# A change to a kernel

A Trainium2 kernel in Tile. Each change is traced through the code before it is run; then its result is given, and at the end why.

## The inputs

From the reference program:

~~~python
D_MODEL = 1024
BATCH = 1
SEQ = 1024
DEPTH = 2
CHUNK = 64
Q_BLOCK = 128
N_MIXERS = 2
N_A_LAYERS = (DEPTH + 1) // 2
N_B_LAYERS = DEPTH // 2
FOX_HEADS = 16
FOX_HEAD_DIM = D_MODEL // FOX_HEADS
GLA_HEADS = 4
GLA_DK = D_MODEL // 2
GLA_DV = D_MODEL
GLA_HK = GLA_DK // GLA_HEADS
GLA_HV = GLA_DV // GLA_HEADS
GLA_RANK = 16
GLA_TAU = 16.0
FFN_HIDDEN = int(math.ceil(8 * D_MODEL / 3 / 256) * 256)
N_MOD = 6
EPS = 1e-6
kernel_name = "fox_gla_adaln_hybrid_trunk"
_drawn_inputs = setup_inputs
def setup_inputs(seed: int = 0) -> dict:
    key = jax.random.key(seed)
    ks = jax.random.split(key, 20)
    f32 = jnp.float32
    def nrm(k, shape, fan_in, mult=1.0):
        return jax.random.normal(k, shape, f32) * (mult * fan_in ** -0.5)
    D = D_MODEL
    fox_cols = 3 * D + FOX_HEADS
    gla_cols = 2 * GLA_DK + 2 * GLA_DV + GLA_RANK
    return {
        "x": jax.random.normal(ks[0], (BATCH, SEQ, D), f32),
        "c": jax.random.normal(ks[1], (BATCH, D), f32),
        "ada_w": nrm(ks[2], (DEPTH, D, N_MOD * D), D, 0.5),
        "ada_b": 0.01 * jax.random.normal(ks[3], (DEPTH, N_MOD * D), f32),
        "norm1_g": 1.0 + 0.02 * jax.random.normal(ks[4], (DEPTH, D), f32),
        "norm2_g": 1.0 + 0.02 * jax.random.normal(ks[5], (DEPTH, D), f32),
        "ffn_w_in": nrm(ks[6], (DEPTH, D, 2 * FFN_HIDDEN), D),
        "ffn_w_out": nrm(ks[7], (DEPTH, FFN_HIDDEN, D), FFN_HIDDEN),
        "fox_w_in": nrm(ks[8], (N_A_LAYERS, D, fox_cols), D),
        "fox_b_f": jax.random.uniform(ks[9], (N_A_LAYERS, FOX_HEADS), f32, 1.0, 4.0),
        "fox_w_out": nrm(ks[10], (N_A_LAYERS, D, D), D),
        "gla_w_in": nrm(ks[11], (N_B_LAYERS, D, gla_cols), D),
        "gla_w_a2": nrm(ks[12], (N_B_LAYERS, GLA_RANK, GLA_DK), GLA_RANK),
        "gla_b_a": 0.1 * jax.random.normal(ks[13], (N_B_LAYERS, GLA_DK), f32),
        "gla_g_o": 1.0 + 0.02 * jax.random.normal(ks[14], (N_B_LAYERS, GLA_DV), f32),
        "gla_w_out": nrm(ks[15], (N_B_LAYERS, GLA_DV, D), GLA_DV),
        "final_g": 1.0 + 0.02 * jax.random.normal(ks[16], (D,), f32),
    }
def setup_inputs(seed=0):
    import zlib
    import numpy as np
    out = dict(_drawn_inputs(seed))
    spreads = {}
    factors = {'ada_b': 3.433,
     'norm1_g': 6.463,
     'norm2_g': 6.647,
     'gla_b_a': 5.56,
     'gla_g_o': 8.0,
     'final_g': 2.865}
    for name, (base, spread) in spreads.items():
        noise = np.random.default_rng([zlib.crc32(name.encode()), seed]).standard_normal(out[name].shape)
        drawn = base * np.exp(spread * noise) if base else spread * noise
        out[name] = __import__('jax').numpy.asarray(drawn.astype(out[name].dtype))
    for name, factor in factors.items():
        out[name] = (out[name] * factor).astype(out[name].dtype)
    return out
~~~

## The kernel

This version passes the check below. Parts that the changes do not touch are left out, as marked.

~~~python
from collections import deque
from contextlib import ExitStack, contextmanager
import concourse.bass as bass
import concourse.tile as tile
from concourse import mybir
from concourse._compat import with_exitstack
from concourse.masks import make_identity
F32 = mybir.dt.float32
FR = mybir.dt.float32r
BF16 = mybir.dt.bfloat16
I32 = mybir.dt.int32
AF = mybir.ActivationFunctionType
ALU = mybir.AluOpType
P = 128
S = 1024
# ... lines 16 to 22 left out
NB = S // (2 * CH)
EPS = 1e-6
NSLOT = 54
class Ring:
# ... lines 27 to 30 left out
    def __call__(self, shape, dtype, name):
        s = self.q.popleft()
        self.q.append(s)
# ... lines 34 to 39 left out
def trunk(ctx, tc, x, c, ada_w, ada_b, norm1_g, norm2_g, ffn_w_in, ffn_w_out,
# ... lines 41 to 46 left out
    big = ctx.enter_context(tc.tile_pool(name="big", bufs=1))
# ... lines 48 to 50 left out
    def ps_rings(*counts):
        r, i = [], 0
        for n in counts:
            r.append(Ring(psp, [f"b{j}" for j in range(i, i + n)]))
# ... lines 55 to 63 left out
    class Views:
        def __init__(self, slots, n, shape, nm, dtype=F32):
            self.v = []
            for s in slots:
                t = big.tile([P, n] + shape, dtype, tag=s, name=f"{nm}_{s}")
# ... lines 69 to 85 left out
    ENG = {"P": mybir.EngineType.PE, "D": mybir.EngineType.DVE, "A": mybir.EngineType.Activation,
           "G": mybir.EngineType.Pool, "S": mybir.EngineType.SP}
    def in_order(n):
        last = {}
        for i in nc.cur_bb.bb.instructions[n:]:
            for e, t in ENG.items():
# ... lines 92 to 96 left out
    def weave(a, ta, b, tb, lags=None):
# ... lines 98 to 101 left out
        while a_on or b_on:
            n = len(bb)
            if a_on and (not b_on or ca * tb <= cb * ta):
# ... lines 105 to 107 left out
                for e, h in hist.items():
                    new = [i for i in bb[n:] if i.engine == ENG[e]]
                    h.append(new[-1] if new else h[-1] if h else None)
            else:
# ... lines 112 to 114 left out
                for e, h in hist.items():
# ... lines 116 to 143 left out
    def enter_ffn():
        sl = list(ws.q)
        opr_["r"], opr_["sg"] = Ring(big, sl[:6]), sl[6:]
# ... lines 147 to 151 left out
        opr_["x"] = Views(list(wr.q), 2, [HALF], "xv").v
    def enter_out():
        sl = list(ws.q)
        opr_["r"], opr_["sg"] = Ring(big, sl[2:]), sl[:2]
        opr_["n"] = [0, 0]
        opr_["x"] = Views(list(wr.q), 2, [HALF], "xv").v
        opr_["a"] = opr_["x"] + Views(sl[:2], 2, [HALF], "wa").v
# ... lines 159 to 167 left out
    def leave_ffn():
        if opr_:
            ws.q = deque(opr_["sg"] + list(opr_["r"].q))
            opr_.clear()
    def load_w(src, name, ws=ws, later=False):
        srcs = src if isinstance(src, tuple) else (src,)
        kk, m = srcs[0].shape[0] // P, sum(s_.shape[1] for s_ in srcs)
        raw = wr([P, kk, m], F32, name)
        c0 = 0
        for s_ in srcs:
            nc.sync.dma_start(raw[:, :, c0:c0 + s_.shape[1]], s_.rearrange("(k p) m -> p k m", p=P))
            c0 += s_.shape[1]
        leave_ffn()
        w = Pair(ws([P, kk, m], FR, name + "h"), ws([P, kk, m], FR, name + "l"))
# ... lines 182 to 201 left out
    def behind_one(e, at):
# ... lines 203 to 205 left out
        for i in bb[n:]:
            if i.engine == ENG[e]:
                tc.add_manual_dep(i, at.name, mybir.DependencyInfo(
                    mybir.DependencyClass.NoSync, mybir.DependencyReason.DATA), reason="order")
    @contextmanager
    def behind_all():
# ... lines 212 to 214 left out
        for i in bb[n:]:
            for e, at in split_after.items():
                if i.engine == ENG[e]:
                    tc.add_manual_dep(i, at.name, mybir.DependencyInfo(
                        mybir.DependencyClass.NoSync, mybir.DependencyReason.DATA), reason="order")
    def load_w16(src, name, ws=ws, later=False):
        raw = wr([P, 8, 16], F32, name)
        nc.sync.dma_start(raw, src.rearrange("(k p) m -> p k m", p=P))
        w = ws([P, 8, P], FR, name)
# ... lines 224 to 237 left out
    class Weights:
# ... lines 239 to 242 left out
        def next(self):
            while self.loads and len(self.got) < self.depth:
                f, *a = self.loads.popleft()
                self.got.append(f(*a))
            return self.got.popleft()
# ... lines 248 to 252 left out
        cs = hsl(hf)
# ... lines 254 to 273 left out
    take = lambda n: [fr.popleft() for _ in range(n)]
# ... lines 275 to 286 left out
    bank = lambda i, shape, nm: psp.tile(shape, F32, tag=f"b{i}", name=nm)
# ... lines 288 to 391 left out
    def ada_steps(l, j, acc, raw_of, nt, ahead):
        steps, got = deque(range(32 // nt)), deque()
        def load():
            if not steps:
                return
            n = steps.popleft()
            raw = raw_of([P, nt * 256], F32, f"ada{l}{j}{n}").rearrange("p (t c) -> p t c", t=nt)
            ada_load(raw, l, j, n, nt)
            got.append(raw)
        for _ in range(ahead):
            load()
        for n in range(32 // nt):
# ... lines 404 to 406 left out
            raw = got.popleft()
# ... lines 408 to 422 left out
    class Pace:
        def __init__(self):
            self.q = deque()
            self.at = 0.0
        def __call__(self, t):
            self.at += t
            while self.q and self.at >= 0:
                w = next(self.q[0], None)
                if w is None:
                    self.q.popleft()
                else:
                    self.at -= w
            if not self.q:
                self.at = 0.0
# ... lines 437 to 440 left out
    def ada1_queue(js, acc, raws_):
        r = Cycle(raws_)
        for j in js:
            ada1.q.append(ada_steps(1, j, acc, r, 2, len(raws_) - 1))
# ... lines 445 to 451 left out
    def new_h(nm):
        return [Pair(big.tile([P, S], FR, tag=H_SL[2 * k], name=f"{nm}h{k}"),
                     big.tile([P, S], FR, tag=H_SL[2 * k + 1], name=f"{nm}l{k}")) for k in range(8)]
# ... lines 455 to 462 left out
        cs = slice(4 * hf, 4 * hf + 4)
# ... lines 464 to 504 left out
    xT_d = tc.dram_tile([8, P, S], F32, name="xT_d")
# ... lines 506 to 524 left out
    def h_rb():
# ... lines 526 to 528 left out
        rbs.append(rb)
    def rb_copy():
        t = big.tile([P, HALF], F32, tag=rb_sl, name="rbs")
        nc.scalar.copy(t, rbs[0])
        rbs.append(t)
# ... lines 534 to 550 left out
    def first_acc(hf):
        return [(w, bank(3 * hf + i, [P, HALF], f"{nm}s{hf}"))
                for i, (nm, w) in enumerate((("f", wf), ("q", wq0), ("k", wk0)))]
# ... lines 554 to 569 left out
    def rms_cols(ss, nm, psr, n=4):
        ss.sums(psr)
        sp = ss.sp
        sp_ins.append(last_ins())
        rs = sm.tile([P, n], F32, tag="rs", name=f"rs{nm}")
        nc.vector.tensor_scalar(rs, sp, 1.0 / D, EPS, op0=ALU.mult, op1=ALU.add)
        nc.gpsimd.tensor_tensor(rs, rs, mhalf[:, 0:n], op=ALU.pow)
        root_ins.update(D=last_of("D"), G=last_of("G"))
        return rs
    def rms_rows(ss, nm, psr):
        return rms_spread(rms_cols(ss, nm, psr), nm, psr)
    def rms_spread(rs, nm, psr):
        rb = psr([P, HALF], F32, f"rb{nm}")
        for t in range(4):
            nc.tensor.matmul(rb[:, psl(t)], rs[:, t:t + 1].to_broadcast([P, P]), ident, start=True, stop=True)
        rb_ins.append(last_ins())
        return rb
    def norm_half(xs, ss, hs, l, hf, psr, tmp, rest=None):
        rb = rms_rows(ss, f"{l}0{hf}", psr)
        gates = [(SPM, sp_ins[-1]), (RBM, last_ins())]
        cs = hsl(hf)
# ... lines 591 to 593 left out
                nc.scalar.activation(hi, y, AF.Identity, bias=mcol(l, 0, k))
                nc.vector.scalar_tensor_tensor(lo, y, mcol(l, 0, k), hi.bitcast(F32),
                                               op0=ALU.add, op1=ALU.subtract)
            else:
                nc.scalar.activation(y, y, AF.Identity, scale=acol(l, 0, k), bias=mcol(l, 0, k))
                nc.scalar.copy(hi, y)
                nc.gpsimd.tensor_sub(lo, y, hi.bitcast(F32))
        for k in range(8):
            y = tmp()
            if k % 2 == 0:
                nc.vector.scalar_tensor_tensor(y, xs[k][:, cs], acol(l, 0, k), rb, op0=ALU.mult, op1=ALU.mult)
            else:
                nc.vector.tensor_mul(y, xs[k][:, cs], rb)
            if rest is not None and k > 4:
                rest.append(lambda k=k, y=y: parts(k, y))
            else:
                parts(k, y)
        return gates
    class SumSq:
        def __init__(self, v, hf, late, one=True):
            w = slice(256 * (hf % 2), 256 * (hf % 2) + 256) if hf > 1 else slice(0, HALF)
            self.v = [v[i][:, w] for i in ((1, 3, 2, 5, 7, 6, 3, 4) if hf else range(8))]
            self.late = late
            self.n, self.done = (2 if hf > 1 else 4), 0
            self.roots = [self.v[0]] + ([] if one else self.v[6:] if hf > 1 else self.v[6:7])
        def sums(self, psr, upto=None):
            if not self.done:
                self.sp = psr([P, self.n], F32, "sp")
            upto = len(self.roots) if upto is None else upto
            for i in range(self.done, upto):
                for t in range(self.n):
                    nc.tensor.matmul(self.sp[:, t:t + 1], self.roots[i][:, psl(t)], ones, start=i == 0 and t == 0,
                                     stop=i == len(self.roots) - 1 and t == self.n - 1)
                if i < len(self.roots) - 1:
                    self.ahead = last_ins()
            self.done = upto
        def __call__(self, m, xk):
            v = self.v
            nc.scalar.activation(v[m], xk, AF.Square)
            if self.late == 0:
                if 0 < m < 9 - len(self.roots):
                    nc.vector.tensor_add(v[0], v[0], v[m])
                return
            if m > 4 and self.late == LATE1:
                if m == 5:
                    nc.vector.tensor_add(v[4], v[4], v[5])
                    nc.vector.tensor_add(v[0], v[0], v[4])
                elif len(self.roots) == 1:
                    nc.vector.tensor_add(v[0], v[0], v[m])
                elif m == 7:
                    nc.vector.tensor_add(v[6], v[6], v[7])
                return
            d = 1
            while m & d:
                (nc.gpsimd if d == 1 and m < 4 else nc.vector).tensor_add(v[m - 2 * d + 1], v[m - 2 * d + 1], v[m - d + 1])
                d *= 2
    class SumFew(SumSq):
        def __init__(self, v, hf):
            w = slice(256 * (hf % 2), 256 * (hf % 2) + 256) if hf > 1 else slice(0, HALF)
            a = [v[i][:, w] for i in ((1, 2, 3, 0) if hf else range(4))]
            self.v = [a[0]] + [a[1 + i % 3] for i in range(7)]
            self.n, self.done = (2 if hf > 1 else 4), 0
            self.roots = [a[0]] + {0: [], 1: [self.v[6]], 2: [], 3: self.v[6:]}[hf]
        def __call__(self, m, xk):
            v = self.v
            nc.scalar.activation(v[m], xk, AF.Square)
            if 0 < m < 8 - (0 if len(self.roots) == 1 else 2):
                nc.vector.tensor_add(v[0], v[0], v[m])
            elif m == 7 and len(self.roots) == 2:
                nc.vector.tensor_add(v[6], v[6], v[7])
    fr = deque(fl)
    vring = Ring(big, take(8))
    qk_free = deque(take(8) + s1_sl)
    qk_all = list(qk_free)
    cumr = Ring(big, take(2))
    lpr = Ring(big, take(3))
    ptr = Ring(big, take(4))
    otr = Ring(big, take(2))
    assert not fr
    sr, tr, orr, pj = ps_rings(2, 3, 1, 2)
# ... lines 674 to 690 stand in the diff
        nc.scalar.mul(QA[0:64, cs], ps[0:64, :], SC)
        nc.scalar.mul(QB[64:128, cs], ps[64:128, :], SC)
        nc.vector.scalar_tensor_tensor(QA[64:128, cs], ps[0:64, :], SC, QA[0:64, cs].bitcast(F32),
                                       op0=ALU.mult, op1=ALU.subtract)
        nc.vector.scalar_tensor_tensor(QB[0:64, cs], ps[64:128, :], SC, QB[64:128, cs].bitcast(F32),
                                       op0=ALU.mult, op1=ALU.subtract)
# ... lines 697 to 704 stand in the diff
        nc.scalar.copy(KB[0:64, cs], ps[64:128, :])
        nc.vector.tensor_sub(KLA[0:64, cs], ps[0:64, :], KA[0:64, cs].bitcast(F32))
        nc.vector.tensor_sub(KLB[64:128, cs], ps[64:128, :], KB[64:128, cs].bitcast(F32))
    def w_loads(wmat, lo, w=P):
        return [(load_w, wmat[:, lo:lo + w], f"w{lo}_")]
    def v_loads(wmat, lo):
        return [(load_w, wmat[psl(k0, 4), lo:lo + 256], f"wv{lo}_{k0}") for k0 in (0, 4)]
    def out_loads(wmat, k0, kc):
        mw = 1024 // kc
        return [(load_w, wmat[psl(k0, kc), m0:m0 + mw], f"wo{k0}_{m0}") for m0 in range(0, D, mw)]
    NPR = NFH // 2
    ODS = (3, 4, 4)
    OD, OC = ODS[0], len(ODS)
    OAT = [sum(ODS[:c_]) for c_ in range(OC)]
    def is_raw(nm_, i):
        return nm_ in ("T3", "T4")
    GROUPS = [(kind, i) for i in range(NPR) for kind in (0, 1)]
    OGROUPS = [(2 + c_, i) for c_ in range(OC) for i in range(4)]
    def op_tile(shape, nm):
        return opr_["r"]([P, 2] + shape, FR, nm)
    def as_pair(t):
        return Pair(t[:, 0], t[:, 1])
    def depth(gr):
        return 4 if gr[0] < 2 else ODS[gr[0] - 2]
    def op_raw(l, gr, abs_, ring=0):
        if not opr_:
            enter_ffn()
        n = depth(gr)
        c0 = (gr[0] * FH if gr[0] < 2 else 0) + gr[1] * 2 * P
        k0 = 0 if gr[0] < 2 else 2 * OAT[gr[0] - 2]
        w = (ffn_w_in if gr[0] < 2 else ffn_w_out)[l]
        for ab in abs_:
            r = raw_view(ring)[:, 0:n * P].rearrange("p (k m) -> p k m", k=n)
            c1 = c0 + ab[0] * P
            if gr[0] < 2:
                src = w[psl(k0 + n * ab[1], n), c1:c1 + P].rearrange("(k p) m -> p k m", p=P)
            else:
                src = w[psl(k0, 2 * n), c1:c1 + P].rearrange("(k h p) m -> h p k m", h=2, p=P)[ab[1]]
            nc.sync.dma_start(r, src)
            raws.setdefault(gr, {})[ab] = r
    def op_block(l, gr, ab, *after):
        t = op_tile([depth(gr), P], f"o{l}{gr[0]}{gr[1]}{ab[0]}{ab[-1]}")
        split(t[:, 0], t[:, 1], raws[gr][ab])
        for a in after:
            op_raw(l, *a)
        return as_pair(t)
    def op_sums(l, gr, *after):
        r = raws[gr]
        a11, a21, a22 = r[A11], r[A21], r[A22]
        n = depth(gr)
        s1 = opr_["s1"][:, 0:n * P].rearrange("p (k m) -> p k m", k=n)
        r["s"] = s1
        nc.gpsimd.tensor_add(s1, a21, a22)
        nc.gpsimd.tensor_sub(a21, a11, a21)
        nc.gpsimd.tensor_sub(a11, s1, a11)
        t = op_tile([n, P], f"o{l}{gr[0]}{gr[1]}s")
        split(t[:, 0], t[:, 1], s1)
        for a in after:
            op_raw(l, *a)
        return as_pair(t)
    def make_s4(gr):
        r = raws[gr]
        nc.gpsimd.tensor_sub(r[A12], r[A12], r[A11])
    def op_s2(l, gr):
        w = op_block(l, gr, A11)
        r = raws[gr]
        nc.gpsimd.tensor_sub(r["s"], r[A11], r[A12])
        return w
    def op_s24(l, gr):
        w = op_block(l, gr, A11)
        make_s4(gr)
        return w
    def op_a12(l, gr):
        w = op_block(l, gr, A12)
        make_s4(gr)
        return w
    def op_first(l, gr, ab, *loads):
        for a in loads:
            op_raw(l, *a)
        return op_block(l, gr, ab)
# ... lines 785 to 789 left out
    def ow_sums(g, ring):
# ... lines 791 to 803 left out
        for nms, r in (((7, 5), raw[1]), ((6, 3), raw[0])):
            d = tc.dram_tile([P, 2, 4, P], F32, name=f"ow{g}{nms[0]}")
            nc.sync.dma_start(d, r)
            ow_d.update({(nm_, g): d[:, j] for j, nm_ in enumerate(nms)})
# ... lines 808 to 828 left out
    def ffn_loads(l):
# ... lines 830 to 836 left out
        for a, n in zip(gs, gs[1:] + [None]):
# ... lines 838 to 870 left out
    zt = lpr([16, S], F32, "zt")
    nbf = cst.tile([16, 1], F32, name="nbf")
    nc.vector.tensor_scalar(nbf, bf, -1.0, None, op0=ALU.mult)
    ze = lpr([16, S], F32, "ze")
    cum = lpr([16, S], F32, "cum")
# ... lines 876 to 879 left out
        cs = hsl(hf)
# ... lines 881 to 891 left out
    def v_split(g, tp, ps):
        v = vring([P, 2, 4, 2, 64], FR, f"v{g}{tp}")
        parts = v.rearrange("p t h a d -> p (t h) a d")
        split(parts[:, :, 0, :], parts[:, :, 1, :], ps.rearrange("p t (h d) -> p (t h) d", h=4))
        vts[g].append(v)
    cums = {}
    def load_cum(h):
        if h < 16:
            cums[h] = cumr([P, S], F32, f"cum{h}")
# ... lines 901 to 1000 left out
    for n, (d, hf) in enumerate(rest0):
# ... lines 1002 to 1013 left out
        for p_ in steps.get(n, ()):
# ... lines 1015 to 1062 left out
    def scores(u):
        p, a, g = u
        t = qkt[p]
        Qs, K1, KL = (t["QA"], t["KA"], t["KLA"]) if a == 0 else (t["QB"], t["KB"], t["KLB"])
# ... lines 1067 to 1074 left out
        for qi in range(2):
# ... lines 1076 to 1078 left out
            for n_, (k0, k1) in enumerate(zip(cuts, cuts[1:])):
# ... lines 1080 to 1098 left out
    def outputs(u, lps):
# ... lines 1100 to 1104 left out
        def trans(b):
# ... lines 1106 to 1114 left out
            pt = ptr([P, 2, 4, P], FR, f"pt{p}{a}{g}{b}")
            split(pt[:, 0, 0:n, :], pt[:, 1, 0:n, :], tp[:, 0:n, :])
            pts.append(pt)
# ... lines 1118 to 1145 left out
    def finish(u, lps):
        p, a, g = u
        if (a, g) == (0, ORDER[0]):
            oTs[p] = otr([P, S], F32, f"oT{p}")
# ... lines 1150 to 1166 left out
                elif i == 3:
                    load_far(h + 1)
                    load_cum(h + 2)
                if p:
                    ada0p(0.8)
                if pending[0] is not None:
                    yield from finish(*pending[0])
                pending[0] = (u, lps)
        if p == 7:
            yield from finish(*pending[0])
    def chain(*gs):
        for g in gs:
            yield from g
    acc0 = acc_r([P, 2, HALF], F32, "acc0")
    ada0p.q.append(ada_pool(0, 5, acc0[:, 0, 256:512], acc0[:, 1]))
    acc0 = acc0[:, 0, 0:256]
    for j in (2, 3, 4):
        ada0.q.append(ada_steps(0, j, acc0, wr, 4, 0))
    run(v_half(0, 0, gates_end))
    q_evac(accs[1][1][1], qkt[0], 1)
    k_evac(accs[1][2][1], qkt[0], 1)
    run(v_half(0, 1, lambda: split_after.update((e, last_of(e)) for e in "ADG")))
    in_order(begin)
    v_last = last_of("D")
    mask_last(0)
    mask_near(0)
    mask_far()
    for p in range(7):
        parts = [qk_proj(p + 1, 0), qk_proj(p + 1, 1)]
        if p < 6:
            parts.insert(1, v_half(p // 2 + 1, p % 2))
        weave(attention(p), 23.0, chain(*parts), 31.0 if p < 6 else 20.8, LAGS)
    ada0.flush()
    ada0p.flush()
    def dump(name, tiles):
        if name in dbg:
            for k in range(8):
                nc.sync.dma_start(dbg[name][k], tiles[k])
    def dump_d(name, src):
        if name in dbg:
            for k in range(8):
                t_ = wr([P, S], F32, f"dump{name}{k}")
                nc.sync.dma_start(t_, src[k])
                nc.sync.dma_start(dbg[name][k], t_)
    def reload_h(src_d, hs, k, nm):
        raw = wr([P, S], F32, f"{nm}{k}")
        nc.sync.dma_start(raw, src_d[k])
        split(hs[k].hi, hs[k].lo, raw)
    def out_chunk(k0, kc, hs, xs, l, j, nm, halves, after=None, before=None, mt=2, behind=None):
        for m in range(8):
            if before is not None:
                yield from before(m)
            if m % mt == 0:
                wt = feed.next()
            ms = psl(m % mt)
            for hf in halves:
                cs = hsl(hf)
                ps = pj([P, width(hf)], F32, f"{nm}{k0}{m}{hf}p")
                for k in range(kc):
                    with ExitStack() as es:
                        for m_, ins in behind or ():
                            if m >= m_ and k == 0:
                                es.enter_context(tc.issue_after(ins))
                        mm3(ps, wt.hi[:, k, ms], wt.lo[:, k, ms], hs[k0 + k].hi[:, cs], hs[k0 + k].lo[:, cs],
                            k == 0, k == kc - 1)
                    yield 0.65
                nc.vector.scalar_tensor_tensor(xs[m][:, cs], ps, mcol(l, j, m), xs[m][:, cs],
                                               op0=ALU.mult, op1=ALU.add)
                if after is not None:
                    after(m, hf)
    def last_chunk(k0, kc, hs, xs, l, j, nm, v, norm, mt=2, each=None, meanwhile=None, one=True):
        behind = None
        for hf in (0, 2, 3) if each else (0, 1):
            sq = SumSq(v, hf, (0 if each else LATE1) if hf else 8, one and hf < 3 or not hf)
            def after(m, h_, sq=sq):
                sq(m, xs[m][:, hsl(h_)])
                if each:
                    each(m, h_)
                if meanwhile:
                    meanwhile()
# ... lines 1247 to 1253 stand in the diff
    def fox_tail():
        for k in range(4):
            reload_h(oT_d, oh, k, "or")
        nc.sync.dma_start(xs[0], xT_d[0])
        def ahead(k):
            if 3 <= k < 6:
                reload_h(oT_d, oh, k + 1, "or")
            if k < 7:
                nc.sync.dma_start(xs[k + 1], xT_d[k + 1])
            yield 0.01
        yield from out_chunk(0, 4, oh, xs, 0, 2, "fo", (0, 1), before=ahead)
    weave(attention(7), 27.0, fox_tail(), 36.0, LAGS)
    split(oh[7].hi, oh[7].lo, oTs[7])
    dump_d("oT", oT_d)
    ws.q.extend(list(lpr.q)[:2])
    rest = [s_ for s_ in fl if s_ not in x_slots and s_ not in wr.q and s_ not in ws.q]
    early = [s_ for s_ in rest if s_ in list(vring.q) + qk_all + list(cumr.q)]
    rest = early + [s_ for s_ in rest if s_ not in early] + acc_sl + [s_ for s_ in s1_sl if s_ not in x_slots]
    def ffn_slots(sl):
        assert len(sl) == 19
        ex_sl[:] = sl[16:]
        return {"to": sl[0:4], "b": sl[4:12], "hid": sl[12:16]}
    class Group:
        def __init__(self, kind, i):
            self.kind, self.i = kind, i
    def ffn(l, oh, xs, slots, nm, mid, norm_end, each=None, blocks=None):
        nonlocal pj, pin
        pj, psr = ps_rings(6, 2)
        b = {}
        def block(name, sl):
            b[name] = [big.tile([P, 2, HALF], FR, tag=sl[k], name=f"{name}{l}{k}") for k in range(4)]
        hi = lambda t: t[:, 0]
        lo = lambda t: t[:, 1]
        sv = lambda: Views(slots["to"], 2, [HALF], f"ss{l}").v
        if blocks:
            ss0, sv = blocks[0](sv)
        else:
            sv = sv()
        block("B11", slots["b"][0:4])
        block("B21", slots["b"][4:8])
        yav = Views(slots["hid"], 2, [HALF], f"ya{l}")
        ya = [yav() for _ in range(8)]
        ss1 = []
        sh = lambda k: mcol(l, 3, k)
        ds = sm.tile([P, 4], F32, tag="ds", name=f"ds{l}")
        nc.vector.tensor_sub(ds, modc[:, l, 3, 4:8], modc[:, l, 3, 0:4])
        def normed(y, k, hf, rb):
            nc.vector.scalar_tensor_tensor(y, xs[k][:, hsl(hf)], acol(l, 1, k), rb, op0=ALU.mult, op1=ALU.mult)
        def split_t(t, y, shift=None):
            if shift is None:
                nc.scalar.copy(hi(t), y)
                nc.vector.tensor_sub(lo(t), y, hi(t).bitcast(F32))
            else:
                nc.scalar.activation(hi(t), y, AF.Identity, bias=shift)
                nc.vector.scalar_tensor_tensor(lo(t), y, shift, hi(t).bitcast(F32), op0=ALU.add, op1=ALU.subtract)
        def norm(hf, ss):
            if hf == 1:
                ss1.append(ss)
                return
            rb = rms_rows(ss, f"{l}10", psr)
            gates = [(SPM, sp_ins[-1]), (RBM, last_ins())]
            for k in range(8):
                normed(ya[k], k, 0, rb)
                split_t((b["B11"] + b["B21"])[k], ya[k], sh(k))
            return gates
        if blocks:
            norm(1, blocks[1](sv, norm(0, ss0)))
            pj.q.rotate(2)
        else:
            last_chunk(4, 4, oh, xs, l, 2, nm, sv, norm, one=False)
        dump(f"xa{l}", xs)
        sg = opr_["sg"]
        x_sp = tc.dram_tile([8, P, S], F32, name=f"x_sp{l}")
        for k in range(8):
            nc.sync.dma_start(x_sp[k], xs[k])
        sgt = {}
        def gate_view(i, key):
            if i % 2:
                return xs[key[0]][:, hsl(key[1])]
            if key[0] not in sgt:
                sgt[key[0]] = Views(sg[key[0]:key[0] + 1], 2, [HALF], f"sg{l}{key[0]}").v
            return sgt[key[0]][key[1]]
        hb = Cycle([xs[k].bitcast(FR).rearrange("p (a b) -> p a b", a=2) for k in range(2, 6)])
# ... lines 1337 to 1351 left out
        def tick():
            n_late[0] += 1
            while late and late[0][0] <= n_late[0]:
                late.popleft()[1]()
        def defer(n, f):
            late.append((max(n_late[0] + n, late[-1][0] if late else 0), f))
# ... lines 1358 to 1360 left out
        def hid_done(i, key):
            end = i >= OAT[-1]
            v = {nm_: gate_view(i, k_) for k_, nm_ in BN[end].items()}
# ... lines 1364 to 1366 left out
            got[i] = got.get(i, 0) + 1
# ... lines 1368 to 1407 left out
        pin = Ring(psp, list(pj.q))
        gs = [Group(*g) for g in GROUPS]
        wgs = [[[None, None], [None, None]] for _ in range(2)]
        def plain_tile(kind, m, hf, after=(), steps=()):
            wg = wgs[kind]
            ps = pin([P, HALF], F32, f"p{l}")
            for k in range(8):
# ... lines 1415 to 1423 left out
                if k in dict(steps):
                    at = last_ins()
                    with tc.issue_after(at):
# ... lines 1427 to 1434 left out
        def spread():
            r1.append(rms_spread(r1[0], f"{l}11", psr))
        r1 = []
        plain_tile(0, 0, 0)
        plain_tile(0, 1, 0, (), ((KS[0], lambda: ss1[0].sums(psr, 1)),
                                 (KS[1], lambda: r1.append(rms_cols(ss1[0], f"{l}11", psr))),
# ... lines 1441 to 1449 left out
        def second_half(rb):
            y = y12 + y22
            lows = []
            for k in range(8 + 6):
# ... lines 1454 to 1457 left out
                if 0 <= k < 8:
                    split_t((B12 + B22)[k], y[k], sh(k))
                    lows.append(last_of("D"))
# ... lines 1461 to 1466 left out
        pin.q.extend(psr.q)
# ... lines 1468 to 1480 left out
        bk = list(pin.q)
# ... lines 1482 to 1486 left out
        late_raw = Cycle(list(tmpv) + [opr_["u"][0]])
# ... lines 1488 to 1494 left out
        assert len(sg) == 2 and len(tsl) == 30 and all(len(a) == 7 * n for a, n in zip(SL, ODS))
        def part(c_):
# ... lines 1497 to 1499 left out
            order = list(range(7 * n_k)) if c_ else list(FIRST)
# ... lines 1501 to 1503 left out
            at = lambda n: (nms[n // n_k], n % n_k)
            def fetch(dst, src):
                with tc.issue_after(pre[0]) if pre else ExitStack():
                    nc.sync.dma_start(dst, src)
                if c_ == OC - 1:
                    pre[:] = [last_of("S")]
            def load_raw(n):
                nm_, k = at(n)
# ... lines 1512 to 1515 left out
            for j, n in enumerate(order):
                nm_, k = at(n)
                t = tiles[nm_][k] = big.tile([P, 2, HALF], FR, tag=SL[c_][n], name=f"{nm_}o{l}{c_}{k}")
# ... lines 1519 to 1561 left out
        bk = list(pin.q) + list(pj.q)
# ... lines 1563 to 1565 left out
            zs[i] = big.tile([P, 2, HALF], F32, tag=slots["to"][i], name=f"z{l}{i}")
        UPTO = ([0, 12, 15, 18, 21, 24, 27], [4, 7, 11, 13, 14, 14, 16])
        for c_ in range(OC - 1):
# ... lines 1569 to 1571 left out
            for i in range(4):
# ... lines 1573 to 1575 left out
                def p_(j):
                    ps = prod(feed.next(), o[c_][ONAMES[j]])
                    if i < 3:
                        at = 7 * i + j + 1
                        advance(at * 9 // 21 if not last else sum(at >= a for a in (6, 11, 14, 20)))
                    else:
                        advance(UPTO[c_][j])
                    if last and j == (2 if i < 3 else 4):
                        if i == 3:
                            sv.extend(Views(sb[0:2], 2, [HALF], f"se{l}").v)
# ... lines 1586 to 1614 left out
                if i == 3:
                    ends.extend(gates_)
# ... lines 1617 to 1642 left out
        def meanwhile(g, n):
# ... lines 1644 to 1647 left out
            if ends:
                ends.popleft()()
# ... lines 1650 to 1689 left out
    def norm_mixer(hf, ss, tmp):
        if not hs1:
            hs1.extend(new_h("h1"))
# ... lines 1693 to 1695 left out
        if hf:
            marks.update(root_ins)
            norm_end.append(last_of("A"))
# ... lines 1699 to 1701 left out
    def mid(*js):
        v = Views(slots["hid"], 2, [HALF], f"ad{js[0]}").v
        ada1_queue(js, v[0][:, 0:256], v[1:4])
        ada1.at -= 20.0
# ... lines 1706 to 1709 left out
    split_after.update(marks)
    dump("xb0", xs)
    x_d = tc.dram_tile([8, P, S], F32, name="x_d")
# ... lines 1713 to 1735 left out
    og_d = tc.dram_tile([8, P, S], F32, name="og_d")
# ... lines 1737 to 1743 left out
    S_t = big.tile([P, 2, 2, 256], FR, tag=s_slot, name="S_t")
# ... lines 1745 to 1749 left out
    w2t = big.tile([P, 512], FR, tag=wslot, name="w2t")
    aT = big.tile([P, S], FR, tag=aslot, name="aT")
# ... lines 1752 to 1759 left out
        cs = hsl(hf)
# ... lines 1761 to 1764 left out
    def gv_first(t, wv, after=()):
        if t % 2 == 0:
            vt.append(vr([P, 2, 2, 256], FR, f"gvt0{t}"))
# ... lines 1768 to 1778 left out
    def gv_body(h, wv, tp, sums):
# ... lines 1780 to 1784 left out
        v = vr([P, 2, 2, 256], FR, f"gvt{h}{tp}")
        split(v[:, 0], v[:, 1], ps)
        return v
    def gate_tiles(h):
        return Tr([P, S], F32, f"b16_{h}"), Tr([P, S], F32, f"t2_{h}")
# ... lines 1790 to 1801 left out
    def gate_body(h, bt=None):
# ... lines 1803 to 1815 left out
        ei = Tr([P, S], F32, f"ei{h}")
# ... lines 1817 to 1820 left out
    def head_front(h, b16, t2, ei, nmid, sums):
        wk = feed.next()
        kin = Pair(kir([P, S], FR, f"kih{h}"), kir([P, S], FR, f"kil{h}"))
# ... lines 1824 to 1838 left out
        qt = [Pair(qr([P, S], FR, f"gq{h}{i}h"), qr([P, S], FR, f"gq{h}{i}l")) for i in range(2)]
        for hf in range(2):
# ... lines 1841 to 1844 left out
            for t, f in zip(qt, (ei, b16)):
# ... lines 1846 to 1851 left out
    def head_back(h, kin, qt, t2, dec, vt, gs, need):
        qb, qs = qt
        kd = Pair(kdr([P, 8, P], FR, f"kdh{h}"), kdr([P, 8, P], FR, f"kdl{h}"))
# ... lines 1855 to 1859 left out
        def intra(g):
            ap = atr([P, 4, P], F32, f"at{h}{g}")
# ... lines 1862 to 1867 left out
            ahl = athl([P, 2, 4, P], FR, f"ahl{h}{g}")
            split(ahl[:, 0], ahl[:, 1], az)
            return ahl
        st = {"S": None, "sp": None}
        def state(n):
# ... lines 1873 to 1878 left out
            else:
                nc.vector.scalar_tensor_tensor(Sn, st["S"], dec[:, n:n + 1], kv, op0=ALU.mult, op1=ALU.add)
            st["S"] = Sn
# ... lines 1882 to 1897 left out
        for g in range(2):
# ... lines 1899 to 1904 left out
            for half in range(2):
# ... lines 1906 to 1926 left out
                on_last.update((e, last_of(e)) for e in "AD")
# ... lines 1928 to 1944 left out
    split_after.update(marks)
    gvr = Ring(psp, list(pj.q) + list(opr.q))
# ... lines 1947 to 1953 left out
    split_after.update((e, last_of(e)) for e in "AD")
# ... lines 1955 to 1957 left out
    split_after.update(marks)
    with tc.issue_after(rb_ins[-1]):
        gs = [gsr([P, S], F32, f"gs0{i}") for i in range(2)]
# ... lines 1961 to 1990 left out
    T_SL.update({(nm_, j): H_SL[o_ + j] for nm_, o_ in (("T4", 0), ("T1", 4), ("B21", 12)) for j in range(4)})
    T_SL.update({("B11", j): H_SL[(j + 2) % 4] for j in range(4)})
# ... lines 1993 to 1997 left out
    def ob_split(nm_, j, y):
        t = ob[nm_][j] = big.tile([P, 2, HALF], FR, tag=T_SL[(nm_, j)], name=f"go{nm_}{j}")
        split(t[:, 0], t[:, 1], y)
    def og_load(k, sl):
        og_t[k] = big.tile([P, S], F32, tag=sl, name=f"og{k}_{sl}")
# ... lines 2003 to 2023 left out
    for h in range(4):
# ... lines 2025 to 2027 left out
        if h:
            gs = [gsr([P, S], F32, f"gs{h}{i}") for i in range(2)]
# ... lines 2030 to 2049 left out
    def load_x1(k):
        xs[k] = big.tile([P, S], F32, tag=x_slots[k], name=f"x1_{k}")
# ... lines 2052 to 2060 left out
    def out_blocks(views):
        og_t.update({k: gtile[k] for k in (6, 7)})
# ... lines 2063 to 2076 left out
        split_after.update(on_last)
# ... lines 2078 to 2135 left out
        ends_.extend(pa)
        return sq, sv
    ends_ = []
    def out_ends(sv, behind):
        sq = SumSq(sv, 1, LATE1, False)
        for n in range(8):
            g = n % 4
            ps = ends_[g] if n > 3 else bank(4 + g % 2, [P, HALF], f"od{g}")
            with ExitStack() as es:
                for n_, ins in zip(OUT_N, (i for _, i in behind)):
# ... lines 2146 to 2158 left out
    def final_norm(hf, ss, tmp):
        n = width(hf) // P
        rs = rms_cols(ss, f"f{hf}", pin, n)
        ring = Ring(psp, list(pin.q) + list(pj.q)) if hf == 3 else pin
# ... lines 2163 to 2188 left out
def kernel(**inputs):
# ... lines 2190 to 2196 left out
    for name in _INS:
        a = _np.ascontiguousarray(inputs[name])
        arrays[f"in_{name}_dram"] = a
        args.append(nc.dram_tensor(f"in_{name}_dram", a.shape, _mybir.dt.from_np(a.dtype), kind="ExternalInput").ap())
    for i, (shape, dtype) in enumerate(_OUTS):
        dt = _mybir.dt.from_np(_np.dtype(dtype))
        args.append(nc.dram_tensor(f"out_{i}_dram", shape, dt, kind="ExternalOutput").ap())
# ... lines 2204 to 2208 left out
~~~

## The check

Each version is built for the chip and then run in the instruction-level simulator with its race detector on. The run must end, and the outputs must be finite and agree with the reference within bounds. A version can fail by a data race, a semaphore race, a deadlock, NaN or inf, wrong values, a read of memory that it has not written, or a refusal by the build. The simulator fills memory that was never written with NaN and refuses most reads of bytes that still belong to an earlier tile. Tile gives a tile its slot at its first write; tiles of one tag take their slots in the order in which the code first writes them, while other ready work may be reordered; a deadlock over slots is found when the kernel is built.

## Change 1, to the kernel above

~~~diff
--- before.py
+++ after.py
@@ -674,17 +674,22 @@
     cum_d = tc.dram_tile([16, S], F32, name="cum_d")
     oT_d = tc.dram_tile([8, P, S], F32, name="oT_d")
     SC = -(64 ** -0.5)
-    qk_at = {}
+    qk_at, kl, kl_sl = {}, {}, []
     def qk_tiles(p):
-        at = {nm: qk_free.popleft() for nm in ("QA", "QB", "KA")}
+        at = {nm: qk_free.popleft() for nm in ("QA", "QB")}
         if p:
             before = qk_at.pop(p - 1)
-            at.update(zip(("KB", "KLA", "KLB"), (before[nm] for nm in ("QA", "KA", "KLA"))))
-            qk_free.extend(before[nm] for nm in ("QB", "KB", "KLB"))
+            at.update(KA=before["QA"], KB=before["KA"])
+            qk_free.extend(before[nm] for nm in ("QB", "KB"))
         else:
-            at.update({nm: qk_free.popleft() for nm in ("KB", "KLA", "KLB")})
+            at.update({nm: qk_free.popleft() for nm in ("KA", "KB")})
+        new = {0: ("KLA", "KLB"), 1: ("KLC",)}.get(p, ())
+        for nm in new:
+            kl_sl.append(qk_free.popleft())
+            kl[nm] = big.tile([P, S], FR, tag=kl_sl[-1], name=nm)
         qk_at[p] = at
-        return {nm: big.tile([P, S], FR, tag=sl, name=f"{nm}{p}") for nm, sl in at.items()}
+        t = {nm: big.tile([P, S], FR, tag=sl, name=f"{nm}{p}") for nm, sl in at.items()}
+        return t | {"KLA": kl["KLA"], "KLB": kl["KLC" if p % 2 else "KLB"], "zero": [(kl[nm], nm != "KLA") for nm in new]}
     def q_evac(ps, t, hf):
         cs = hsl(hf)
         QA, QB = t["QA"], t["QB"]
@@ -697,8 +702,8 @@
     def k_evac(ps, t, hf):
         cs = hsl(hf)
         KA, KB, KLA, KLB = t["KA"], t["KB"], t["KLA"], t["KLB"]
-        nc.gpsimd.memset(KLA[64:128, cs].bitcast(F32), 0.0)
-        nc.gpsimd.memset(KLB[0:64, cs].bitcast(F32), 0.0)
+        for z, b in t["zero"]:
+            nc.gpsimd.memset((z[0:64, cs] if b else z[64:128, cs]).bitcast(F32), 0.0)
         nc.scalar.copy(KA[0:64, cs], ps[0:64, :])
         nc.scalar.copy(KB[64:128, cs], ps[64:128, :])
         nc.scalar.copy(KA[64:128, cs], ps[0:64, :])
@@ -1247,7 +1252,7 @@
             run(out_chunk(k0, kc, hs, xs, l, j, f"{nm}{hf}", (hf,), after,
                           mt=mt, behind=behind))
             behind = norm(hf, sq)
-    idle = [s_ for s_ in list(vring.q)[:4] + list(qk_free)[:3]]
+    idle = [s_ for s_ in list(vring.q)[:4] + list(qk_free)[:2] + kl_sl[1:2]]
     oh = new_h("oh")
     x_slots = idle + [list(otr.q)[-1]]
     xs = [big.tile([P, S], F32, tag=x_slots[k], name=f"x0_{k}") for k in range(8)]
~~~

### Trace

1. The diff, hunk by hunk.
- Hunk 1, `qk_tiles`: QA, QB, KA, KB stay per-pair tiles in `big`, with KA on the previous QA slot and KB on the previous KA slot. KLA, KLB (made at p=0) and KLC (made at p=1) become persistent tiles [P, S] FR, their tags kept in `kl_sl`. KLA serves every p, KLB even p, KLC odd p. A list "zero" names the new tiles.
- Hunk 2, `k_evac`: the two GpSimd memsets run only for tiles in "zero": KLA[64:128, cs], KLB[0:64, cs], KLC[0:64, cs].
- Hunk 3: `idle` takes two slots from `qk_free` and `kl_sl[1]` instead of three from `qk_free`; these become tags of `xs`.

2. Size of `qk_free`. It holds `take(8) + s1_sl`; the definition of `s1_sl` is left out. Let N be the total. The old code pops 6 at p=0, then pops 3 and returns 3 at each p, and `[:3]` must give three slots because `x_slots[k]` is read for k up to 7. So N is at least 9, and `s1_sl` has at least one slot. The new code pops 2+2+2 = 6 at p=0. At p=1 it pops 2, returns 2, pops 1. Later it pops 2 and returns 2. The free count ends at N-7, at least 2, so `[:2]` is full and `x_slots` has 4+2+1+1 = 8 entries. No pop meets an empty deque.

3. Slots by hand for N=9, named a0 to a8.
- p=0: QA a0, QB a1, KA a2, KB a3, KLA a4, KLB a5; free a6, a7, a8.
- p=1: QA a6, QB a7, KA a0, KB a2; free a8, a1, a3; KLC takes a8; free a1, a3.
- p=2: QA a1, QB a3, KA a6, KB a0; free a7, a2.
- p=3: QA a7, QB a2, KA a1, KB a6; free a3, a0.
- p=4: QA a3, QB a0, KA a7, KB a1; free a2, a6.
- p=5: QA a2, QB a6, KA a3, KB a7; free a0, a1.
- p=6: QA a0, QB a1, KA a2, KB a3; free a6, a7.
- p=7: QA a6, QB a7, KA a0, KB a2; free a1, a3.
QA and QB of pair p take the QB and KB slots of pair p-2, whose readers were traced in an earlier weave. Within any pair the four slots are distinct from each other and from a4, a5, a8.

4. Slot waits for KA and KB. KA of p+1 takes the slot of QA of p, and KB of p+1 that of KA of p. `scores` reads `t["QA"], t["KA"], t["KLA"]` only when a == 0. Does the first write of KA(p+1) wait for a release that depends on it? The release of QA(p) and KA(p) needs only the a == 0 scores of pair p, which read tiles of pair p and nothing of pair p+1. The `Pace`-driven and weave ordering edges are left out. The set that k_evac(p+1) depends on is QA(p), KA(p), KLA(p), the same three as before, under other destination names. No cycle comes from the printed lines.

5. The persistent KLA. `nc.vector.tensor_sub(KLA[0:64, cs], ps[0:64, :], KA[0:64, cs].bitcast(F32))` for pair p+1 now overwrites the tile that scores of pair p read. Previously, KLB(p+1) was a fresh tile on the slot of KLA(p); Tile held its first write until all readers finished, wherever they stood in the trace. Now only trace order decides. If a score matmul of (p, a=0) is traced after this write, it reads the low part of pair p+1. Tile would order that as read after write, but the write reads KA(p+1), which takes the slot of QA(p), and that slot is held until this same matmul has read QA(p): the build would deadlock.

6. Where does the write fall? `weave(attention(p), 23.0, chain(*parts), 31.0 if p < 6 else 20.8, LAGS)` advances both generators in proportion: `ca * tb <= cb * ta`. The parts are `qk_proj(p + 1, 0)`, `v_half`, `qk_proj(p + 1, 1)`. The a == 0 scores occupy about the first half of attention, 11.5 of 23, if units run head by head, as `(a, g) == (0, ORDER[0])` and `load_cum(h + 2)` suggest. For p=6 the two parts split 20.8 evenly, so the second starts at one half and what it evacuates comes after that. If the second argument of `qk_proj` selects q or k, k_evac is traced after the a == 0 scores. If it selects the half of S, k_evac for half 0 falls at one third for p < 6, inside head A. The body of `qk_proj` is left out.

7. What the printed lines say on that choice. The old slot plan gives Q fresh slots and gives the later-needed K tiles the slots of head A of the running pair. In the old code KB(p+1) took QA(p)'s slot; a ScalarE copy into it traced at one third would have to wait for head A to finish. The placing of `v_half` between the two parts delays the second part to after two thirds. These fit q first, k last, and the plan of the slots only pays in that order. In that order the KLA write follows the last a == 0 score in the trace, and Tile's write-after-read tracking orders it. This rests on inference, not on a printed line.

8. KLB and KLC. At k_evac(p+1) head B of pair p is still running and reads KLB (p even) or KLC (p odd). The write goes to the other tile: p+1=1 KLC, 2 KLB, 7 KLC. Its last readers belong to pair p-1, traced a weave earlier. The alternation keeps the two apart.

9. Zero halves. At p=0 "zero" is [(KLA, False), (KLB, True)]: KLA[64:128] and KLB[0:64], as before. At p=1 it is [(KLC, True)]: KLC[0:64]. `k_evac` runs for both hf, so all 1024 columns are cleared. Later writes touch only KLA[0:64] and KLB/KLC[64:128], so the zeros persist. The memset operands are SBUF, F32 view, start partition 0 or 64, legal on GpSimd. The removed memsets zeroed those halves of each pair's own KLA and KLB tiles, which are now kept. One unseen risk: code that iterates over `qkt[p]` would meet the list "zero"; no such line is printed.

10. Hunk 3. `xs` 4 and 5 take a1 and a3, QB and KB of pair 6, released after attention(6). `xs[6]` takes `kl_sl[1]` = a5, KLB, last read by pair 6; pair 7 uses KLC. Its load `dma_start(xs[k + 1], xT_d[k + 1])` in `fox_tail` therefore waits, for its slot, on nothing in attention(7). a4 and a8 stay outside `x_slots` and enter `rest` through `fl` or `s1_sl`; they are first written after attention(7). The count of `rest` is unchanged, since three slots of `qk_all` go to `x_slots` either way. The slot a8 returns to `rest` through the last list, which may move it in order but keeps the total.

11. Weighing. Counts, zeros, the alternation and the tail slots close on printed lines. The riskiest access is the in-place write of KLA[0:64]; it is closed by `scores` reading KLA only for a == 0 together with the late place of `qk_proj(p + 1, 1)`. If that placement differs, a deadlock over QA(p)'s slot at the build would be first. The forecast is a pass.

Verdict before the run: it passes the check (chance of passing: 80 in 100).

### Result

The version passed the check. It also gave the right result on a Trainium2 chip.

## Why change 1 passed

A near version read memory that it had not written, or went out of bounds:

~~~text
RuntimeError: Attempt to read data for sbuf tensor KLA_201 (id: 72) accessed memory that's potentially conflicting with
  - adas30_s39_13_320 (line 35, id: 86)
~~~

From that version to this one:

~~~diff
--- before.py
+++ after.py
@@ -703,4 +703,6 @@
         cs = hsl(hf)
         KA, KB, KLA, KLB = t["KA"], t["KB"], t["KLA"], t["KLB"]
+        for z, b in t["zero"]:
+            nc.gpsimd.memset((z[0:64, cs] if b else z[64:128, cs]).bitcast(F32), 0.0)
         nc.scalar.copy(KA[0:64, cs], ps[0:64, :])
         nc.scalar.copy(KB[64:128, cs], ps[64:128, :])
~~~

KLA, KLB and KLC are now made once and kept, and each has a half that no evacuation fills. `tensor_sub` writes only `KLA[0:64, cs]` and `KLB[64:128, cs]`, where KLB is KLC for odd p. The other halves get their bytes from one place: `for z, b in t["zero"]: nc.gpsimd.memset((z[0:64, cs] if b else z[64:128, cs]).bitcast(F32), 0.0)`. It runs for KLA and KLB at p=0 and for KLC at p=1. No later printed line writes those halves, so the zeros last. In the kernel before the change two unconditional memsets per `k_evac` did this job.

The near version has no such loop, so `KLA[64:128]` is never written under KLA's name. Its message names a read of `KLA_201` that conflicts with `adas30_s39_13_320`, likely the slot's earlier tile. The reader is likely a matmul in `scores`, whose body is left out. The deciding rule comes from the check and the message, not from a skill page: the simulator refuses most reads of bytes that still belong to an earlier tile. On a chip the stale bytes would likely enter the scores (not run).

The second risk, overwriting a kept tile that pair p still reads, is held off for head B by `kl["KLC" if p % 2 else "KLB"]`.

The trace in hindsight. The forecast was right. Step 9 decided it: it named the writer of each zero half, the lines the near version lacks. The slot table of step 3 recounts correctly for N=9, an assumed value, since `s1_sl` is left out; step 10's a1 and a3 depend on it.

Steps 4, 6 and 7 rested on left-out lines (`weave` edges, `qk_proj`, `scores`); step 7 inferred q first, k last, and left out that the old plan took KA's slot from `qk_free` too, so only KB, KLA and KLB sat on head A's slots. Step 9 assumed `k_evac` runs for both hf. The result settles the slot cycle of step 4, iteration over "zero", and full zero coverage. The KLA overwrite of step 5 gave no error beyond the bounds; the trace order itself stays unprinted.

To carry over. When a tile that was allocated and partly zeroed on every trip becomes persistent, check that each new tile's constant part is written once under its own name before the first read, that later writes avoid it, and that its refill is traced after the last reader of the previous trip.
